# A change to a kernel

A Trainium2 kernel in raw Bass. Each change is traced through the code before it is run; then its result is given, and at the end why.

## The inputs

From the reference program:

~~~python
D_MODEL = 1024
BATCH = 1
SEQ = 256
DEPTH = 2
CHUNK = 64
EPS = 1e-6
N_A = DEPTH // 2
N_B = DEPTH - N_A
A_CHUNK = 128
A_DFF = 2 * D_MODEL
A_GROUPS = 8
A_GROUP_DIM = A_DFF // A_GROUPS
B_HEADS = 16
B_HEAD_DIM = D_MODEL // B_HEADS
N_LEFT_CHUNKS = 8
BAND = (N_LEFT_CHUNKS + 1) * CHUNK
MAX_REL = 256
ATTN_SCALE = B_HEAD_DIM ** -0.5
NEG_INF = -1e30
FFN_HIDDEN = -(-8 * D_MODEL // (3 * 256)) * 256
DEPTH_2 = 1
MEM_LEN = 256
HEAD_DIM = 64
NSA_HEADS = 8
NSA_KV_HEADS = 2
NSA_GROUP = NSA_HEADS // NSA_KV_HEADS
SB_HEADS = 8
MIX_WIDTH = (NSA_HEADS + SB_HEADS) * HEAD_DIM
CMP_LEN = 32
CMP_STRIDE = 16
CMP_HIDDEN = 256
SEL_BLOCK = 64
SEL_TOPK = 16
WINDOW = 512
Q_BLOCK = 128
ROT_DIM = HEAD_DIM // 4
ROPE_THETA = 500000.0
MEM_HEADS = 4
D_FF = 2816
NORM_EPS = 1e-6
NEG = -1e30
FORCE_SCORE = 1e4
KV_W = NSA_KV_HEADS * HEAD_DIM
IN_COLS = sum(IN_SPLITS)
_drawn_inputs = setup_inputs
def setup_inputs(seed=0):
    out = dict(first_inputs(seed))
    for name, value in second_inputs(seed + 1).items():
        if name != "x":
            out[name + "_2"] = value
    return out
def setup_inputs(seed=0):
    import zlib
    import numpy as np
    out = dict(_drawn_inputs(seed))
    spreads = {}
    factors = {'a_sgu_norm': 5.47,
     'kv_norm': 8.0,
     'b_norm': 8.0,
     'b_rel_bias': 5.303,
     'ffn_norm': 2.988,
     'nsa_q_norm_2': 8.0,
     'nsa_kc_norm_2': 8.0,
     'nsa_ks_norm_2': 8.0,
     'nsa_kw_norm_2': 8.0,
     'cmp_pos_k_2': 8.0,
     'cmp_pos_v_2': 3.128,
     'mem_x_norm_2': 8.0,
     'mem_kv_norm_2': 8.0,
     'mem_q_norm_2': 8.0,
     'mem_k_norm_2': 8.0,
     'ffn2_norm_2': 3.257}
    for name, (base, spread) in spreads.items():
        noise = np.random.default_rng([zlib.crc32(name.encode()), seed]).standard_normal(out[name].shape)
        drawn = base * np.exp(spread * noise) if base else spread * noise
        out[name] = __import__('jax').numpy.asarray(drawn.astype(out[name].dtype))
    for name, factor in factors.items():
        out[name] = (out[name] * factor).astype(out[name].dtype)
    return out
~~~

## The kernel

This version passes the check below. Parts that the changes do not touch are left out, as marked.

~~~python
from collections import deque
from contextlib import ExitStack
import concourse.bass as bass
import numpy as np
from concourse import mybir
ACT = mybir.ActivationFunctionType
ALU = mybir.AluOpType
AX = mybir.AxisListType
F32 = mybir.dt.float32
F32R = mybir.dt.float32r
I32 = mybir.dt.int32
D = 1024
# ... lines 13 to 23 left out
class Queues:
# ... lines 25 to 28 left out
    def put(self, eng, fn, after=(), signal=True):
# ... lines 30 to 35 left out
    def pe(self, fn, after=(), signal=False):
        return self.put("pe", fn, after, signal)
    def act(self, fn, after=()):
        return self.put("act", fn, after)
    def dve(self, fn, after=()):
        return self.put("dve", fn, after)
    def pool(self, fn, after=()):
        before = [(self.sem["pool"], self.n["pool"], "pool")] if self.n["pool"] else []
        return self.put("pool", fn, [*after, *before])
    def dma(self, fn, sem, value, after=()):
        self.q["sp"].append((tuple(after), fn, sem, 16))
        return (sem, value, sem.name)
    def now(self):
        return [(self.sem[e], n, e) for e, n in self.n.items() if n]
    def run(self, eng, e):
        seen = {}
        for after, fn, sem, inc in self.q[eng]:
            for s, value, key in after:
                if seen.get(key, 0) < value:
# ... lines 55 to 61 left out
class Weights:
    def __init__(self, Q, raw, raw_sem, half_sem, slots, units):
        self.Q, self.raw, self.raw_sem, self.half_sem, self.units = Q, raw, raw_sem, half_sem, units
        self.free = deque((s, ()) for s in slots)
# ... lines 66 to 74 left out
    def load(self):
# ... lines 76 to 89 left out
        dst = self.raw[r][:, 1024 * half:1024 * half + cols]
        self.loaded[i] = self.Q.dma(lambda e: e.dma_start(dst, ap), sem, value, after)
# ... lines 92 to 94 left out
    def slot(self):
        for f in self.free:
# ... lines 97 to 103 left out
    def begin(self):
# ... lines 105 to 108 left out
        self.free.remove(f)
# ... lines 110 to 113 left out
        t_hi = self.Q.act(lambda e: e.activation(hi[:, 0:cols], raw, ACT.Copy), [self.loaded[i], *last_use])
        self.begun.append((i, f, t_hi))
        return True
    def end(self):
        if not self.begun:
            return
        i, f, t_hi = self.begun.popleft()
        cols = self.units[i][1]
        raw = self.raw_of(i)
        (hi, lo), last_use = f
        t_lo = self.Q.dve(
            lambda e: e.tensor_tensor(lo[:, 0:cols], raw, hi[:, 0:cols].bitcast(F32), ALU.subtract),
            [self.loaded[i], *last_use, t_hi],
        )
        n, half = self.place[i]
        self.raw_read[n % NRAW] += [t_hi, t_lo]
        self.ready.append((hi, lo, (t_hi, t_lo), f[0], cols))
        if i >= HALVES or half:
            self.load()
    def take(self):
        if not self.ready and not self.begun:
            self.begin()
        if not self.ready:
            self.end()
        return self.ready.popleft()
    def release(self, unit, last_use):
        self.free.append((unit[3], (last_use,)))
    def give(self, slot, last_use):
        self.extra = slot
        self.free.append((slot, tuple(last_use)))
    def lend(self):
        slot, last_use = self.free.popleft()
        return slot, last_use
    def withdraw(self):
        f = next(f for f in self.free if f[0] is self.extra)
        self.free.remove(f)
        return list(f[1])
def block(nc, io, out, upto=99):
    ctx = ExitStack()
    sem = lambda name: ctx.enter_context(nc.semaphore(name))
    Q = Queues(sem)
    base = 16512
    K = 1024
# ... lines 157 to 167 left out
    off += 8 * K
    xT = (at("xThi", [128, 8, 256], F32R, off), at("xTlo", [128, 8, 256], F32R, off + 8 * K))
    off += 16 * K
    junk = at("junk", [128, D], F32, off)
    tmp = [at(f"tmp{h}", [128, 4, 128], F32, off + 4 * K + 2 * K * h) for h in range(2)]
    off += 8 * K
    ident = at("ident", [128, 128], F32, off)
    iota_t = at("iota_t", [128, 128], I32, off + 512)
    gains = at("gains", [128, 88], F32, off + 1024)
    stats = at("stats", [128, 608], F32, off + 1376)
    bsp = at("bsp", [128, 8], F32, off + 3808)
    off += 3840
    slot5 = off
    slot(5, off)
    own = off + 16 * K
    END = 229368 - base
    PS = [ctx.enter_context(nc.psum_tensor(f"ps{i}", [128, 512], F32)) for i in range(8)]
# ... lines 185 to 190 stand in the diff
        assert n_stat[0] <= 608
        return stats[:, n_stat[0] - n:n_stat[0]]
    def flat(a):
        return a[:, :, :].rearrange("p a b -> p (a b)")
    def half_of(parts, t):
        return [a[:, :, 128 * t:128 * t + 128] for a in parts]
    t_iota = Q.pool(lambda e: e.iota(iota_t[:, :], [[1, 128]], base=0, channel_multiplier=-1))
    t_ident = Q.pool(lambda e: e.tensor_scalar(ident[:, :], iota_t[:, :], 0.0, None, op0=ALU.is_equal), [t_iota])
    mhalf = stat()
    t_mhalf = Q.pool(lambda e: e.memset(mhalf, -0.5))
    first_use = stat()
    Q.act(lambda e: e.activation(first_use, mhalf, ACT.Gelu), [t_mhalf])
    def load(dst, src, name, after=()):
        s = sem("ld_" + name)
        return Q.dma(lambda e: e.dma_start(dst, src), s, 16, after)
    xin = io["x"].rearrange("(t p) d -> t p d", p=128)
    def load_x(t, h):
# ... lines 208 to 247 left out
    W = Weights(Q, raw, [sem(f"raw{i}") for i in range(NRAW)], [sem(f"raw_half{i}") for i in range(HALVES // 2)], slots[:5], units)
# ... lines 249 to 253 left out
    def mm(ps, w, m, start, stop, after=(), signal=False):
        return Q.pe(lambda e: e.matmul(ps, w, m, start=start, stop=stop), after, signal)
    def three(ps, a, b, start, stop, after=(), signal=False):
        mm(ps, a[0], b[0], start, False, after)
        mm(ps, a[0], b[1], False, False)
        return mm(ps, a[1], b[0], False, stop, signal=signal)
    def transposes(bank, srcs, after):
        tok = None
# ... lines 262 to 271 left out
    def square_sum(src, cols, after):
        ss = stat()
        tok = Q.act(lambda e: e.activation(junk[:, 0:cols], src, ACT.Square, accum_out=ss), [*after, *junk_free])
# ... lines 275 to 285 left out
    def scaled_half(t, h, bank, t_t, g, t_g, parts, free):
        hi, lo = (a[:, 4 * h:4 * h + 4, 128 * t:128 * t + 128] for a in parts)
# ... lines 288 to 293 left out
        ps_free[bank] = [t_m]
        yield
        t_hi = Q.act(lambda e: e.activation(hi, tmp[h][:, :, :], ACT.Copy), [t_m, *free])
        yield
        t_lo = Q.dve(lambda e: e.tensor_tensor(lo, tmp[h][:, :, :], hi.bitcast(F32), ALU.subtract), [t_m, t_hi, *free])
        tmp_free[h] = [t_lo]
        return [t_hi, t_lo]
    def scaled_steps(t, banks, t_t, g, t_g, parts, free):
        halves = [scaled_half(t, h, banks[h], t_t[h], g, t_g, parts, free) for h in range(2)]
        for s in halves:
            next(s)
        ready = []
        for s in halves:
            yield
            next(s)
# ... lines 309 to 313 left out
    def residual_half(t, h, t_d, bank, factor):
        xs = x[t][:, 512 * h:512 * h + 512]
        ps = PS[bank][:, :]
        if factor == 1.0:
            tok = Q.dve(lambda e: e.tensor_tensor(xs, ps, xs, ALU.add), [t_d, t_x[t][h]])
        else:
            tok = Q.dve(lambda e: e.scalar_tensor_tensor(out=xs, in0=ps, scalar=factor, in1=xs, op0=ALU.mult, op1=ALU.add), [t_d, t_x[t][h]])
        ps_free[bank] = [tok]
        t_x[t][h] = tok
    def residual(t, t_d, banks, factor):
        for h in range(2):
            residual_half(t, h, t_d[h], banks[h], factor)
    def project(bank, parts, ready, pair, cols=512, kts=range(8), last=False):
        ps = PS[bank][:, 0:cols]
        n = pair[0][4] // cols
        for kt in kts:
# ... lines 330 to 336 left out
            done_with = last and kt % n == n - 1
            tok = three(ps, [a[:, kt, :] for a in parts], b, kt == 0, kt == 7, after, kt == 7 or done_with)
# ... lines 339 to 341 left out
    def project_T(bank, parts, ready, pair, cols, first, n):
        for i in range(n):
            ps = PS[bank][:, 256 * i:256 * i + 256]
            for kt in range(8):
                u = pair[kt // 4]
                c = cols * (kt % 4) + first + 128 * i
# ... lines 348 to 350 left out
                tok = three(ps, [u[p][:, c:c + 128] for p in range(2)], [a[:, kt, :] for a in parts], kt == 0, kt == 7, after, i == n - 1 and kt == 7)
# ... lines 352 to 354 left out
    def project_steps(bank, parts, ready, pair, cols=512, n=2):
        for kt in range(0, 8, n):
            if kt:
                yield
            tok = project(bank, parts, ready, pair, cols, range(kt, kt + n))
        return tok
    def now(steps):
        while True:
            try:
                next(steps)
            except StopIteration as stop:
                return stop.value
    def ahead(steps, n):
        for _ in range(n):
            next(steps, None)
    def down_bank(h, bank, hT, t_h, us, kts, first, last):
        for i, kt in enumerate(kts):
            u = us[kt // 2]
            b = [u[p][:, D * (kt % 2) + 512 * h:D * (kt % 2) + 512 * h + 512] for p in range(2)]
            after = [*t_h, *(ps_free[bank] if first else ())] if i == 0 else []
            if i == 0 or kt % 2 == 0:
                after += [*u[2]]
            tok = three(PS[bank][:, :], [a[:, kt, :] for a in hT], b, first and i == 0, last and i == len(kts) - 1, after, i == len(kts) - 1)
        return tok
    def down(banks, hT, t_h, us, kts, first, last):
        return [down_bank(h, banks[h], hT, t_h, us, kts, first, last) for h in range(2)]
    def sums_of_x1(banks, hT, t_h, us, kts, first, done_with, at_last=None):
        n = len(kts) // 2
        down_bank(0, banks[0], hT, t_h, us, kts[:n], first, False)
        yield
        toks = [down_bank(0, banks[0], hT, t_h, us, kts[n:], False, True)]
# ... lines 386 to 388 left out
        toks.append(down_bank(1, banks[1], hT, t_h, us, kts, first, True))
        drop(done_with, toks[1])
        return toks
    class End:
        def __init__(self, t_d0, tail, banks, factor, spare=DB[0], long=False):
            self.t_d0, self.tail, self.banks, self.factor, self.spare, self.long = t_d0, tail, banks, factor, spare, long
    def norm_of(t, t_turned):
        return rms(t)
    def enter(end, wants, first, norm=norm_of):
        banks = XB, end.spare
        ready, r = [[], []], [None, None]
        residual(0, end.t_d0, end.banks[0], end.factor)
# ... lines 401 to 406 left out
        else:
# ... lines 408 to 415 left out
            residual(1, t_d, end.banks[1], end.factor)
        r[0] = norm(0, t_t[0][1])
        if end.long:
            first(range(0, 2), *r[0], ready[0][0])
            t_d = now(end.tail)
            residual(1, t_d, end.banks[1], end.factor)
            first(range(2, 4), *r[0], ready[0][0])
        else:
            first(range(0, 4), *r[0], ready[0][0])
        t_t.append(turn_x(1, banks[1]))
        ready[1].append(scaled_xT(1, banks[1], t_t[1], *wants(1)))
        first(range(4, 8), *r[0], ready[0][0])
        r[1] = norm(1, t_t[1][1])
        return [(*r[t], ready[t]) for t in range(2)], banks, t_t
    def split_evac(ps, dst, after, free):
        hi, lo = dst
        t_hi = Q.act(lambda e: e.activation(hi, ps, ACT.Copy), [*after, *free])
        t_lo = Q.dve(lambda e: e.tensor_tensor(lo, ps, hi.bitcast(F32), ALU.subtract), [*after, *free, t_hi])
        return [t_hi, t_lo]
# ... lines 435 to 452 left out
    def gmlp():
# ... lines 454 to 479 left out
        ub_free, ssv, t_v, t_wsp = [[], []], [None, None], [None, None], [None, None]
        def spatial_weights(t):
# ... lines 482 to 484 left out
            t_hi = Q.act(lambda e: e.activation(hi, junk[:, :], ACT.Copy), [t_m])
            t_lo = Q.dve(lambda e: e.tensor_tensor(lo, junk[:, :], hi.bitcast(F32), ALU.subtract), [t_m, t_hi])
            junk_free[:] = [t_lo]
            return [t_hi, t_lo]
        def warm(n):
            for _ in range(n):
                mm(PS[7][:, 0:128], ident[:, :], ident[:, :], True, True, [t_ident])
# ... lines 492 to 505 left out
        pair = [W.take(), W.take()]
        project(GB[0], half_of(xT, 0), ready, pair, 512, range(4))
        t_t = turn_x(1, DB[0])
        pair += [W.take(), W.take()]
        t_p0 = [project(GB[0], half_of(xT, 0), ready, pair, 512, range(4, 8))]
        ready = scaled_xT(1, DB[0], t_t, gain(0), t_gain, xT, [])
        pr.append((*rms(1), ready))
        t_p0.append(project(GB[1], half_of(xT, 1), ready, pair, last=True))
        W.begin()
        for c in range(4):
            if c:
                pair = [W.take(), W.take()]
            if c == 1:
# ... lines 519 to 521 left out
                t_gs.update({i: load_gs(i) for i in range(2)})
            for t in range(2):
                r, t_r, ready = pr[t]
                bank = GB[t]
                t_p = project(bank, half_of(xT, t), ready, pair, last=t) if c else t_p0[t]
# ... lines 527 to 533 left out
                t_hi = Q.act(lambda e, hi=hi, g=g: e.activation(hi, g, ACT.Copy), [t_g])
                ss, t_ss = square_sum(g, 512, [t_g])
                t_lo = Q.dve(lambda e, hi=hi, lo=lo, g=g: e.tensor_tensor(lo, g, hi.bitcast(F32), ALU.subtract), [t_g, t_hi])
                ub_free[t] = [t_lo, t_ss]
# ... lines 538 to 542 left out
                t_v[t] = [t_hi, t_lo]
# ... lines 544 to 553 left out
        def u_project(c, t, pair, t_gs):
            r, t_r, ready = pr[t]
            bank = GB[t]
            t_p = project(bank, half_of(xT, t), ready, pair, last=t)
            for g in range(2):
                vs = [a[:, 512 * c + 256 * g:512 * c + 256 * g + 256] for a in vparts[t]]
                t_sp = three(PS[sp_bank][:, 256 * g:256 * g + 256], [a[:, 2 * c + g, :] for a in wsp[t]], vs, True, True,
                             [*t_v[t], *t_wsp[t], *ps_free[sp_bank]] if g == 0 else (), g == 1)
# ... lines 562 to 564 left out
            t_m = Q.dve(lambda e: e.tensor_tensor(m, PS[sp_bank][:, :], gs[c % 2][:, :], ALU.mult), [t_sp, t_gs, *tmp_free[t]])
# ... lines 566 to 573 left out
        def u_turn(t, t_uv):
            t_t = transposes(turn_bank, [ub[t][:, 128 * i:128 * i + 128] for i in range(4)], [t_uv])
            ub_free[t] = [t_t]
            t_uvT[t] = split_evac(PS[turn_bank][:, :], [flat(a) for a in uvT[t]], [t_t], uvT_free[t])
            ps_free[turn_bank] = t_uvT[t]
        uv, t_d = [None, None], [None, None]
        for c in range(4):
            pair = [W.take(), W.take()]
            _, uv[0] = u_project(c, 0, pair, t_gs[c])
            W.end()
            if c > 0:
                u_turn(1, uv[1])
                dn = [W.take(), W.take()]
                t_d[0] = down(DB[0], uvT[0], t_uvT[0], dn, range(4), c == 1, False)
# ... lines 588 to 595 left out
            if c > 0:
                t_d[1] = down(DB[1], uvT[1], t_uvT[1], dn, range(4), c == 1, False)
# ... lines 598 to 601 left out
        xT_free[:] = [[t_p], [t_p]]
# ... lines 603 to 605 left out
        dn = [W.take(), W.take()]
        t_d0 = down(DB[0], uvT[0], t_uvT[0], dn, range(4), False, True)
        return End(t_d0, sums_of_x1(DB[1], uvT[1], t_uvT[1], dn, range(4), False, dn, W.end), DB, 1.0)
    def ffn(k, end, done, wants, factor, norm=norm_of, hook=None):
# ... lines 610 to 615 left out
        def gated(t, t_p, r, t_r):
            bank = GB[t]
            t_s = Q.act(lambda e: e.activation(sil[t][:, :], PS[bank][:, 0:256], ACT.Silu, scale=r), [t_p, t_r, *sil_free[t]])
            t_h = Q.dve(lambda e: e.scalar_tensor_tensor(out=hid[t][:, :], in0=PS[bank][:, 256:512], scalar=r, in1=sil[t][:, :], op0=ALU.mult, op1=ALU.mult),
# ... lines 620 to 623 left out
        def turn(t):
            t_t = transposes(XB[t], [hid[t][:, 128 * i:128 * i + 128] for i in range(2)], [t_hid[t]])
            hid_free[t] = [t_t]
            t_hT[t] = split_evac(PS[XB[t]][:, 0:256], [flat(a) for a in hT[t]], [t_t], hT_free[t])
            ps_free[XB[t]] = t_hT[t]
        pair = []
        def first(kts, r, t_r, ready):
            if kts[0] % 4 == 0:
                pair.append(W.take())
# ... lines 633 to 635 left out
        pr, _, _ = enter(end, wants, first, norm)
        for c in range(FFN_CHUNKS):
            if c > 0:
                pair = [W.take(), W.take()]
                gated(0, project(GB[0], half_of(xT, 0), pr[0][2][0], pair), *pr[0][:2])
                turn(1)
                dn = [W.take()]
                t_d[0] = down(DB[0], hT[0], t_hT[0], dn, range(2), c == 1, False)
# ... lines 644 to 647 left out
            t_p = project(GB[1], half_of(xT, 1), pr[1][2][0], pair, last=True)
# ... lines 649 to 653 left out
            if c > 0:
                t_d[1] = down(DB[1], hT[1], t_hT[1], dn, range(2), c == 1, False)
# ... lines 656 to 659 left out
        xT_free[:] = [[t_p], [t_p]]
# ... lines 661 to 663 left out
        dn = [W.take()]
        t_d0 = down(DB[0], hT[0], t_hT[0], dn, range(2), False, True)
        return End(t_d0, sums_of_x1(DB[1], hT[1], t_hT[1], dn, range(2), False, dn), DB, factor)
    def attention(end, done, done_own):
# ... lines 668 to 682 left out
        oT = (at("a_oThi", [128, 8, 256], F32R, o), at("a_oTlo", [128, 8, 256], F32R, o + 8 * K))
# ... lines 684 to 691 left out
        def load_bias(g):
            b = bias[g % 2]
            src = bass.AP(tensor=io["rel"].tensor, offset=513 * 4 * g + 129, ap=[[1, 128], [513, 4], [1, 256]])
            t = Q.dma(lambda e: e.dma_start(b[:, :, :], src), sem_b[g % 2], 16 * (g // 2 + 1), [*done, *bias_free[g % 2]])
# ... lines 696 to 698 left out
        def keep_v(g, t, t_p):
            bank = GB[t]
            t_e = Q.act(lambda e: e.activation(V[t][:, 512 * g:512 * g + 512], PS[bank][:, :], ACT.Copy, scale=pr[t][0]), [t_p, pr[t][1], *done])
# ... lines 702 to 705 left out
        def project_kq(g, what, pair, bank):
            dst, free, parts, scale = (kT, kT_free, xT, rb) if what == "k" else (qT, qT_free, qx, rb8)
            ready = [[*a, *b] for a, b in zip(*(p[2][what == "q"] for p in pr))]
            t_p = yield from project_T(bank, parts, ready, pair, 512, 256 * (g % 2), 2)
            d = dst[g % 2]
            t_e = Q.dve(lambda e: e.tensor_tensor(d[:, :, :], PS[bank][:, :].rearrange("p (a b) -> p a b", a=2),
                                                  scale[:, :].unsqueeze(1).to_broadcast([128, 2, 256]), ALU.mult), [t_p, *t_rb, *free[g % 2]])
# ... lines 713 to 718 left out
        def scores(g):
# ... lines 720 to 725 left out
            for i in range(0, 4, 2):
                mx = stat(4)
                for part in range(2):
                    for j in (i, i + 1):
# ... lines 730 to 733 left out
                        tok = mm(PS[bank][:, cols[part][0]], q, k, True, True, [t_kT[g], t_qT[g], *ps_free[bank]] if part == 0 else (), part == 1)
# ... lines 735 to 759 left out
        O_bank = 7
        t_o = {}
        def mix(g, fill):
            t_pt = {}
            def turn(j):
# ... lines 765 to 768 left out
                put = (lambda e: e.activation(flat(d), PS[bank][:, 0:384], ACT.Copy)) if j % 2 else (
                    lambda e: e.tensor_copy(flat(d), PS[bank][:, 0:384]))
                t_pt[j] = (Q.act if j % 2 else Q.dve)(put, [t_t, *PT_free[j % 2]])
                ps_free[bank] = [t_pt[j]]
            def pv(h):
                p = PT[h % 2]
                v = [V[t][:, 256 * g + 64 * h:256 * g + 64 * h + 64] for t in range(2)]
                ps = PS[O_bank][64 * (h % 2):64 * (h % 2) + 64, 256 * (h // 2):256 * (h // 2) + 256]
                mm(ps[:, 0:128], v[0], p[:, 2, :], True, True, [t_pt[h], t_V[0][g // 2], t_V[1][g // 2], *(ps_free[O_bank] if h == 0 else ())])
                mm(ps[:, 128:256], v[0], p[:, 0, :], True, False)
                tok = mm(ps[:, 128:256], v[1], p[:, 1, :], False, True, (), True)
# ... lines 780 to 793 left out
            t_o[g] = split_evac(PS[O_bank][:, :], [a[:, 2 * g:2 * g + 2, :].rearrange("p a b -> p (a b)") for a in oT], [tok], done)
            ps_free[O_bank] = t_o[g]
        def pair_of():
            return [W.take(), W.take()]
        pair_v = pair_of()
        def first(kts, r, t_r, ready):
            first.t_p = project(GB[0], half_of(xT, 0), ready, pair_v, 512, kts)
        W.begin()
        W.begin()
        pr, banks, t_t = enter(end, with_gain(1), first)
# ... lines 804 to 807 left out
        keep_v(0, 0, first.t_p)
# ... lines 809 to 827 left out
        def others():
            pk, pq = pair_k, pair_q
            for g in range(1, 4):
# ... lines 831 to 840 left out
                if g == 3:
                    W.give(slots[5], [t])
                    xT_free[:] = [[t], [t]]
                yield
            for u in range(2):
                for g0, g1 in ((0, 2), (2, 3)):
                    while len(wo) < g1:
                        wo.append(W.take())
                    for h in range(2):
                        for g in range(g0, g1):
                            t = down_bank(h, O_banks[u][h], half_of(oT, u), t_o[g], wo, range(2 * g, 2 * g + 2), g == 0, False)
                            if u and h:
                                W.release(wo[g], t)
                            yield
        wo = []
        O_banks = ((0, 1), (4, 5))
# ... lines 857 to 869 left out
        wo.append(W.take())
        W.pump(2)
        W.begin()
        t_d0 = [down_bank(h, O_banks[0][h], half_of(oT, 0), t_o[3], wo, range(6, 8), False, True) for h in range(2)]
        return End(t_d0, sums_of_x1(O_banks[1], half_of(oT, 1), t_o[3], wo, range(6, 8), False, wo[3:]), O_banks, 1.0, (6, 7))
# ... lines 875 to 953 left out
    def head_rms(a, n, scratch, after, rows=128, scratch_free=()):
# ... lines 955 to 960 left out
    def head_norm(a, n, g, t_g, scratch, after, rows=128, scratch_free=()):
# ... lines 962 to 966 left out
    def rope(a, n, cs, scratch, after, rows=128):
# ... lines 968 to 973 left out
    def gain_rows(dst, name, after):
        return load(dst, io[name].unsqueeze(0).to_broadcast([128, 64]), name, after)
    def mem_keys(done):
        t_g = gain_rows(M.gmk[:, :], "mem_k_norm", done)
        t_gq = gain_rows(M.gmq[:, :], "mem_q_norm", done)
        t_g = Q.pool(lambda e: e.tensor_tensor(M.gmk[:, :], M.gmk[:, :], M.gmq[:, :], ALU.mult), [t_g, t_gq])
# ... lines 980 to 990 left out
        pair = [W.take(), W.take()]
        t_n = []
        for t in range(2):
# ... lines 994 to 996 left out
            t_e = Q.act(lambda e, t=t, r=r, bank=bank: e.activation(M.kv[t][:, :], PS[bank][:, 0:256], ACT.Copy, scale=r), [t_p, t_r, *done])
            M.t_vm = Q.act(lambda e, t=t, r=r, bank=bank: e.activation(M.vm[t][:, :], PS[bank][:, 256:512], ACT.Copy, scale=r), [t_p, t_r, *done])
# ... lines 999 to 1011 left out
    def final_norm(done):
# ... lines 1013 to 1022 left out
        return norm, lambda t: (gg, t_gg, xT, xT_free[t])
    def mixer(end):
# ... lines 1025 to 1033 left out
        oT = (put("oThi", [128, 4, 256], F32R), put("oTlo", [128, 4, 256], F32R))
# ... lines 1035 to 1058 left out
        CA = put("CA", [128, 4, 128])
# ... lines 1060 to 1076 left out
        def pair_of():
            return [W.take(), W.take()]
        t_E1, t_E2, t_G, t_QK = [None] * 2, [None] * 2, [None] * 2, [[], []]
        pair = pair_of()
        def keep(t, dst, cols, t_p):
            bank = GB[t]
            r, t_r, _ = pr[t]
            tok = Q.act(lambda e: e.activation(dst, PS[bank][:, 0:cols], ACT.Copy, scale=r), [t_p, t_r, *done_own])
            ps_free[bank] = [tok]
            return tok
        def first(kts, r, t_r, ready):
            first.t_p = project(GB[0], half_of(xT, 0), ready, pair, 512, kts)
        t_CA = []
        def turn_c(t):
            bank = XB[t]
            twice = tmp[t][:, :, :].rearrange("p a (b d) -> p a b d", b=2)
            t_2 = Q.act(lambda e: e.activation(twice, E1[t][:, 0:256].rearrange("p (a d) -> p a d", a=4).unsqueeze(2).to_broadcast([128, 4, 2, 64]), ACT.Copy),
                        [t_E1[t], *tmp_free[t]])
# ... lines 1095 to 1098 left out
            for par in range(2):
                p = slice(64 * par, 64 * par + 64)
                tok = Q.act(lambda e, p=p, par=par: e.activation(CA[p, :, 64 * t:64 * t + 64], v[p, :, :, par], ACT.Copy), [t_t, *done_own])
            ps_free[bank] = [tok]
            t_CA.append(tok)
        def flat_blocks(kv):
            Ff = junk[:, 0:480].rearrange("p (j c) -> p j c", j=16)
            for h in range(2):
                src = bass.AP(tensor=CA[:, :, :].tensor, offset=CA[:, 2 * kv + h, :].offset, ap=[CA[:, :, :].ap[0], [1, 16], [8, 15]])
                t_f = Q.dve(lambda e, h=h, src=src: e.tensor_tensor(Ff[:, :, 15 * h:15 * h + 15], src, pe_[:, kv, :].unsqueeze(2).to_broadcast([128, 16, 15]), ALU.add),
                            [t_CA[0], t_CA[1], t_pe, *junk_free])
            hi, lo = F[kv]
            t_hi = Q.act(lambda e: e.activation(hi[:, :, :], Ff, ACT.Copy), [t_f, *done_mem])
            t_lo = Q.dve(lambda e: e.tensor_tensor(lo[:, :, :], Ff, hi[:, :, :].bitcast(F32), ALU.subtract), [t_f, t_hi, *done_mem])
            junk_free[:] = [t_lo]
            return [t_hi, t_lo]
# ... lines 1115 to 1126 left out
        def compress_out(kv, t_g, bank):
# ... lines 1128 to 1132 left out
            for i in range(2):
                tok = mm(PS[bank][0:30, 256:320], H1T[:, i, :], w2[:, kv, i, :], i == 0, i == 1, [t_e, t_w2] if i == 0 else (), i == 1)
# ... lines 1135 to 1149 left out
        def norm_qk(t):
# ... lines 1151 to 1153 left out
            junk_free[:] = [next(steps)]
# ... lines 1155 to 1159 left out
        def turn_qk(t):
# ... lines 1161 to 1163 left out
            t_qnT[t] = Q.act(lambda e: e.activation(qnT[:, :, cs], PS[XB[0]][:, :].rearrange("p (a b) -> p a b", a=4), ACT.Copy, scale=0.125), [t_t, *done_own])
            ps_free[XB[0]] = [t_qnT[t]]
            t_t = transposes(XB[1], [a[:, 8 + 2 * i:10 + 2 * i, :].rearrange("p h d -> p (h d)") for i in range(2)], t_QK[t])
            t_KT[t] = Q.act(lambda e: e.activation(KT[:, :, cs], PS[XB[1]][:, 0:256].rearrange("p (a b) -> p a b", a=2), ACT.Copy), [t_t, *done_own])
            ps_free[XB[1]] = [t_KT[t]]
        t_sT = {}
        def project_s(what, i, pair):
            bank = GB[i]
            dst, scale = (sT[0], rb8) if what == "q" else (sT[1], rb)
            ready = [[*a, *b] for a, b in zip(pr[0][2][0], pr[1][2][0])]
            t_p = yield from project_T(bank, xT, ready, pair, 512, 256 * i, 2)
            t_sT[what, i] = Q.dve(lambda e: e.tensor_tensor(dst[:, 2 * i:2 * i + 2, :], PS[bank][:, :].rearrange("p (a b) -> p a b", a=2),
# ... lines 1176 to 1178 left out
        t_SV = [None, None]
        def project_sv(t, pair):
            t_p = project(GB[t], half_of(xT, t), pr[t][2][0], pair)
            t_SV[t] = keep(t, SV[t][:, :], 512, t_p)
            return t_p
        def stick_scores(f, banks):
            zm = ZM[f]
            tok = [None, None]
            for j in range(2):
# ... lines 1188 to 1191 left out
                mm(ps[:, 0:256], k[:, 0:128], q[:, 0:256], True, True, deps)
                tok[j] = mm(ps[:, 256:384], k[:, 128:256], q[:, 128:256], True, True, (), True)
            return tok
        def stick_logs(f, banks, tok, free):
            zm = ZM[f]
            ev = []
            for j in range(2):
                ev.append(Q.dve(lambda e, j=j: e.tensor_tensor(zm[:, j, :], PS[banks[j]][:, 0:384], flat(M.strict), ALU.add), [tok[j], *M.t_const, *free]))
                ps_free[banks[j]] = [ev[-1]]
            z, e_ = flat(zm), flat(L[f])
            return Q.act(lambda e: e.activation(e_, z, ACT.Abs), [*ev, *lent[1]])
        t_L, t_a = [None] * 4, {}
        def stick_softplus(fs, t_a):
            for func, scale, bias in ((ACT.Exp, -1.0, 0.0), (ACT.Ln, 1.0, 1.0)):
                for f in fs:
                    e_ = flat(L[f])
                    t_a[f] = Q.act(lambda e, e_=e_, func=func, scale=scale, bias=bias: e.activation(e_, e_, func, scale=scale, bias=bias), [t_a[f]])
            yield
# ... lines 1210 to 1216 stand in the diff
        def nsa_scores(f, j, turn=None):
            mx, nm, sm, rc = stat(6), stat(6), stat(6), stat(6)
            p = slice(64 * j, 64 * j + 64)
            for n, (cs, bk, ps_, tq, what) in enumerate(pieces):
                q = qnT[p, f, 128 * tq:128 * tq + 128]
                k = kcT[p, 0:30] if what == "c" else KT[p, int(what == "w"), 0:128 * tq + 128]
                tok = mm(PS[S_bank[bk]][:, ps_], q, k, True, True, [*ps_free[S_bank[0]], *ps_free[S_bank[1]], *t_qnT, *t_KT, t_kcT] if n == 0 else (), n == 5)
            if turn:
                nsa_turn(*turn)
            for n, (cs, bk, ps_, tq, what) in enumerate(pieces):
                mask = M.cmask[:, tq, j, :] if what == "c" else M.causal[:, 128 * (1 - tq):256]
                t_a = Q.dve(lambda e, n=n, cs=cs, bk=bk, ps_=ps_, mask=mask: e.tensor_tensor_reduce(
                    SB_[j][:, cs], PS[S_bank[bk]][:, ps_], mask, 1.0, -3.0e38, ALU.add, ALU.max, mx[:, n:n + 1]), [tok, *M.t_const, *sb_free[j]])
            ps_free[S_bank[0]] = ps_free[S_bank[1]] = [t_a]
            t_n = Q.dve(lambda e: e.tensor_scalar(nm, mx, -1.0, 1e29, op0=ALU.mult, op1=ALU.min), [t_a])
            for n, (cs, *_) in enumerate(pieces):
                t_e = Q.act(lambda e, n=n, cs=cs: e.activation(
# ... lines 1234 to 1241 left out
                    tok = Q.dve(lambda e, n=n, cs=cs: e.tensor_scalar(SB_[j][:, cs], SB_[j][:, cs], rc[:, n:n + 1], None, op0=ALU.mult), [t])
                t_w[f, j] = tok
            return weights
        t_pt = [None, None]
        def nsa_turn(f, j):
            b0, b1 = XB
            a = SB_[j]
            t_0 = transposes(b0, [a[:, 128 * i:128 * i + 128] for i in range(4)], [t_w[f, j]])
            t_1 = transposes(b1, [a[:, 512:640], a[:, 640:768]], [t_w[f, j]])
            for i, c in enumerate((768, 800)):
                t_1 = Q.pe(lambda e, i=i, c=c: e.transpose(PS[b1][0:30, 256 + 128 * i:384 + 128 * i], a[:, c:c + 30], ident[:, :]), (), i == 1)
            sb_free[j] = [t_1]
            d = PT[j]
            e0 = Q.act(lambda e: e.activation(d[:, 0:512], PS[b0][:, :], ACT.Copy), [t_0, *PT_free[j]])
            ps_free[b0] = [e0]
            e1 = Q.act(lambda e: e.activation(d[:, 512:768], PS[b1][:, 0:256], ACT.Copy), [t_1, *PT_free[j]])
            e2 = Q.act(lambda e: e.activation(d[0:30, 768:1024], PS[b1][0:30, 256:512], ACT.Copy), [t_1, *PT_free[j]])
# ... lines 1259 to 1281 stand in the diff
                ps, l = PS[C_bank[j]], L[f][:, j, :]
                mm(ps[:, 0:128], M.tri[:, :], l[:, 0:128], True, True, [t_L[f], *M.t_const, *ps_free[C_bank[j]]])
                mm(ps[:, 256:384], M.tri[:, :], l[:, 256:384], True, True)
                mm(ps[:, 128:256], M.tri[:, :], l[:, 128:256], True, False)
                tok[j] = mm(ps[:, 128:256], M.ones[:, :], l[:, 256:384], False, True, (), True)
            for j in range(2):
                t_E = Q.dve(lambda e, j=j: e.tensor_tensor(ZM[f][:, j, :], ZM[f][:, j, :], PS[C_bank[j]][:, 0:384], ALU.subtract), [tok[j]])
                ps_free[C_bank[j]] = [t_E]
            return Q.act(lambda e: e.activation(flat(L[f]), flat(ZM[f]), ACT.Exp), [t_E])
# ... lines 1291 to 1301 stand in the diff
        pr, _, _ = enter(end, with_gain(6), first)
        done_mem = Q.now()
        done_mem += W.withdraw()
        W.end()
        t_rb = rms_rows(rb, rb8, [p[0] for p in pr], [p[1] for p in pr], done_own, (6, 7))
        ahead(t_rb, 1)
        W.end()
        t_E1[0] = keep(0, E1[0][:, :], 512, first.t_p)
        c = [turn_c(0), turn_c(1)]
        next(c[0])
        t_p = project(GB[1], half_of(xT, 1), pr[1][2][0], pair)
        drop(pair, t_p)
        t_E1[1] = keep(1, E1[1][:, :], 512, t_p)
        next(c[1])
        W.pump(2)
        pair = pair_of()
        for t in range(2):
            t_p = project(GB[t], half_of(xT, t), pr[t][2][0], pair)
# ... lines 1320 to 1322 left out
            t_q = Q.act(lambda e, q=q, r=r, bank=GB[t]: e.activation(q, PS[bank][:, :].rearrange("p (k f d) -> p k f d", k=2, f=4), ACT.Copy, scale=r),
                        [t_p, t_r, *done_mem])
            ps_free[GB[t]] = [t_q]
            t_s = Q.act(lambda e, t=t: e.activation(QK[t][:, 8:10, :].rearrange("p h d -> p (h d)"), E1[t][:, 256:384], ACT.Copy), [t_E1[t], *done_mem])
# ... lines 1327 to 1332 left out
        for t in range(2):
            t_p = project(GB[t], half_of(xT, t), pr[t][2][0], pair, 280)
            t_E2[t] = keep(t, E2[t][:, :], 280, t_p)
            if not t:
                W.pump(1)
            t_QK[t].append(Q.act(lambda e, t=t: e.activation(QK[t][:, 10:12, :].rearrange("p h d -> p (h d)"), E2[t][:, 0:128], ACT.Copy), [t_E2[t], *done_mem]))
# ... lines 1339 to 1342 left out
        next(n[0])
        pair = pair_of()
        now(project_s("k", 0, pair))
        next(n[1])
# ... lines 1347 to 1349 left out
        t_g = compress_hidden(0, t_F[0], DB[0][0])
        W.begin()
        pair = [W.take()]
# ... lines 1353 to 1355 left out
        next(kc)
        now(n[0])
        W.end()
        pair.append(W.take())
# ... lines 1360 to 1362 left out
        next(key)
# ... lines 1364 to 1366 left out
        o = next(a for s, a in zip(slots, slot_at) if s is lent[0])
        L = [put(f"L{f}", [128, 2, 384]) for f in range(4)]
# ... lines 1369 to 1383 left out
        next(vc)
# ... lines 1385 to 1388 left out
        t_v = Q.dve(lambda e: e.tensor_copy(vcmp[:, :], vc[0]), [vc[1], *done_own])
        ps_free[XB[0]] = [t_v]
        W.end()
        done_c = Q.now()
        sb_free, PT_free = [done_c, done_c], [done_c, done_c]
        for t in range(2):
            g = G[:, t, :]
            tok = Q.act(lambda e, t=t, g=g: e.activation(g, E2[t][:, 256:280], ACT.Exp, scale=-1.0), [t_E2[t], *done_own])
            tok = Q.dve(lambda e, g=g: e.tensor_scalar(g, g, 1e38, 1.0, op0=ALU.min, op1=ALU.add), [tok])
            t_G[t] = Q.dve(lambda e, g=g: e.reciprocal(g, g), [tok])
        logs = stick_softplus(range(4), t_a)
        next(logs)
        ws = [nsa_scores(0, 0)]
        pair = pair_of()
        project_sv(0, pair)
        ws.append(nsa_scores(0, 1))
        now(logs)
        ws[0]()
        t_p = project_sv(1, pair)
        drop(pair, t_p)
        xT_free[:] = [[t_p], [t_p]]
        oS = [a[:, 4:8, :] for a in xT]
        wo = {}
# ... lines 1412 to 1418 stand in the diff
        def out_bank(*args):
# ... lines 1420 to 1429 stand in the diff
                nsa_turn(f, 0)
                W.begin()
                out_bank(0, 1, range(0, 2), True, False)
                W.end()
            t_A = stick_sums(f)
            nsa_turn(f, 1)
# ... lines 1436 to 1441 stand in the diff
                for h in range(2):
                    out_bank(0, h, [2], False, False)
# ... lines 1444 to 1451 stand in the diff
        def tail():
            for i, fs in enumerate((range(0, 2), range(2, 4))):
                for h in range(2):
                    t = yield from out_steps(1, h, fs, i == 0, i == 1)
                    if i:
                        t_d1.append(t)
                    if h:
                        drop([wo[i], wo[2 + i]], t)
                        if i:
                            W.give(slots[5], [t])
                            xT_free[1] = [t]
                    yield
        xT_free[0] = [t_d0[1]]
        W.pump(1)
        return t_d0, tail(), t_d1
    def to_mem(t_d0, rest, t_d1):
        o = M.fixed
        def put(name, shape, dt=F32):
# ... lines 1470 to 1478 left out
        oT = (put("oThi", [128, 2, 256], F32R), put("oTlo", [128, 2, 256], F32R))
        assert o <= END
        done = Q.now()
        g, t_g, parts, _ = with_gain(7)(0)
        t_q, t_e, r_q, t_w, t_o = ([None, None] for _ in range(5))
        PT_free = [done, done]
        def queries(t, r, t_r, ready):
            bank = 0
            t_p = project(bank, half_of(xT, t), ready, wq, 256)
            xT_free[t] = [t_p]
            t_e[t] = Q.act(lambda e: e.activation(q[t][:, :, :].rearrange("p h d -> p (h d)"), PS[bank][:, 0:256], ACT.Copy, scale=r), [t_p, t_r, *done])
# ... lines 1490 to 1495 left out
        def turn_q(t, bank):
            t_t = transposes(bank, [q[t][:, 2 * i:2 * i + 2, :].rearrange("p h d -> p (h d)") for i in range(2)], [t_e[t]])
            t_q[t] = Q.act(lambda e: e.activation(qT[:, :, 128 * t:128 * t + 128], PS[bank][:, 0:256].rearrange("p (a b) -> p a b", a=2), ACT.Copy, scale=0.125), [t_t, *done])
            ps_free[bank] = [t_q[t]]
        def scores(t, banks):
            mx, nm, sm, rc = stat(4), stat(4), stat(4), stat(4)
            t_s = {}
            for j in range(4):
                p = slice(64 * (j % 2), 64 * (j % 2) + 64)
                bank = banks[j % 2]
                t_s[j % 2] = mm(PS[bank][:, 256 * (j // 2):256 * (j // 2) + 256], qT[p, j // 2, 128 * t:128 * t + 128], M.kmT[p, j // 2, :], True, True,
# ... lines 1507 to 1511 left out
            t_m = Q.dve(lambda e: e.tensor_tensor(nm, mx, r, ALU.mult), [t_m, t_r])
# ... lines 1513 to 1520 left out
            t_w[t] = [Q.dve(lambda e, f=f: e.tensor_tensor(sb[t][:, 2 * f:2 * f + 2, :], sb[t][:, 2 * f:2 * f + 2, :],
                                                           rc[:, 2 * f:2 * f + 2].unsqueeze(2).to_broadcast([128, 2, 256]), ALU.mult), [t_c]) for f in range(2)]
        def turn_p(t, banks):
            t_pt = []
            for f in range(2):
                bank = banks[f]
                t_t = transposes(bank, [sb[t][:, 2 * f + i // 2, 128 * (i % 2):128 * (i % 2) + 128] for i in range(4)], [t_w[t][f]])
                t_pt.append(Q.act(lambda e, f=f, bank=bank: e.activation(flat(PT[f]), PS[bank][:, :], ACT.Copy), [t_t, *PT_free[f]]))
                ps_free[bank] = [t_pt[f]]
            return t_pt
        def mix(t, t_pt, bank):
            for f in range(2):
                for j in range(2):
                    h = 2 * f + j
                    ps = PS[bank][64 * j:64 * j + 64, 128 * f:128 * f + 128]
                    for i in range(2):
                        tok = mm(ps, M.vm[i][:, 64 * h:64 * h + 64], PT[f][:, 2 * j + i, :], i == 0, i == 1,
                                 [t_pt[f], M.t_vm, *(ps_free[bank] if h == 0 else ())] if i == 0 and j == 0 else (), i == 1)
# ... lines 1539 to 1545 stand in the diff
        r = rms(0)
        ahead(rest, 2)
        wq = [W.take()]
        W.begin()
        W.end()
        queries(0, *r, ready)
        ahead(rest, 1)
# ... lines 1553 to 1559 stand in the diff
        halves = []
# ... lines 1561 to 1567 stand in the diff
            next(halves[h])
            if not h:
                next(s[0])
            next(halves[h])
        ready.append(now(halves[1]))
        now(s[0])
        r = rms(1)
        W.begin()
        W.end()
        queries(1, *r, ready)
        t_pt = turn_p(0, XB)
        turn_q(1, 1)
        mix(0, t_pt, DB[0][0])
        wo = [W.take()]
        next(s[1])
        t_d0 = down(XB, half_of(oT, 0), t_o[0], wo, range(2), True, True)
        next(s[1])
        def tail():
            now(s[1])
            yield
            t_pt = turn_p(1, DB[1])
            yield
            mix(1, t_pt, 1)
# ... lines 1591 to 1593 left out
            t_d = down(DB[1], half_of(oT, 1), t_o[1], wo, range(2), True, True)
            drop(wo, t_d[1])
            return t_d
        return End(t_d0, tail(), (XB, DB[1]), 1.0, DB[0], True)
    def with_gain(g):
        return lambda t: (gain(g), t_gain, xT, xT_free[t])
    end = gmlp()
    done = Q.now()
    end = ffn(0, end, done, with_gain(3), 1.0)
    if upto > 1:
        end = attention(end, done, Q.now())
        done = Q.now()
        end = ffn(1, end, done, with_gain(4), 1.0)
    if upto > 2:
        own_memory()
        norm, wants = final_norm(done)
        steps, consts = mem_keys(done), mixer_constants(done)
        def beside(c):
            if c == 0:
                ahead(consts, 1)
            if c == MEM_CHUNK:
                W.pump(2)
            if 1 <= c <= MEM_CHUNK or c == MEM_CHUNK + 2:
                ahead(steps, 1)
            if c == MEM_CHUNK + 4:
                ahead(consts, 1)
# ... lines 1620 to 1626 stand in the diff
    if upto > 4:
        end = to_mem(t_d0, steps, t_d1)
    if upto > 5:
        end = ffn(3, end, Q.now(), with_gain(9), 0.5)
    residual(0, end.t_d0, end.banks[0], end.factor)
    residual(1, now(end.tail) or t_d1, end.banks[1], end.factor)
    oout = out.rearrange("(t p) d -> t p d", p=128)
    fin = []
    for t in range(2):
        for h in range(2):
            cs = slice(512 * h, 512 * h + 512)
            fin.append(Q.dma(lambda e, t=t, cs=cs: e.dma_start(oout[t][:, cs], x[t][:, cs]), sem(f"st{t}{h}"), 16, [t_x[t][h]]))
    Q.q["sp"].append((tuple(fin), None, None, 0))
    with nc.Block() as blk:
        @blk.sync
        def _(e):
            Q.run("sp", e)
        @blk.tensor
# ... lines 1645 to 1709 left out
def kernel(**inputs):
# ... lines 1711 to 1715 left out
    io = {n[3:]: nc.dram_tensor(n, v.shape, _mybir.dt.from_np(v.dtype), kind="ExternalInput").ap() for n, v in arrays.items()}
# ... lines 1717 to 1719 left out
~~~

## The check

Each version is built for the chip and then run in the instruction-level simulator with its race detector on. The run must end, and the outputs must be finite and agree with the reference within bounds. A version can fail by a data race, a semaphore race, a deadlock, NaN or inf, wrong values, a read of memory that it has not written, or a refusal by the build. The simulator fills memory that was never written with NaN and refuses most reads of bytes that still belong to an earlier tile.

## Change 1, to the kernel above

~~~diff
--- before.py
+++ after.py
@@ -185,6 +185,7 @@
     ps_free = [()] * 8
     junk_free, tmp_free, xT_free = [], [[], []], [[], []]
     GB, XB, DB = (0, 1), (2, 3), ((4, 5), (6, 7))
+    MB = ((1, 5), (6, 7))
     n_stat = [0]
     def stat(n=1):
         n_stat[0] += n
@@ -1210,7 +1211,7 @@
             for f in fs:
                 z, e_ = flat(ZM[f]), flat(L[f])
                 t_L[f] = Q.dve(lambda e, z=z, e_=e_: e.scalar_tensor_tensor(out=e_, in0=z, scalar=0.0, in1=e_, op0=ALU.max, op1=ALU.add), [t_a[f]])
-        O_banks, S_bank, C_bank = (0, 1), (4, 5), (6, 7)
+        O_bank, S_bank, C_bank = 0, (4, 5), (6, 7)
         pieces = [(slice(768, 798), 1, slice(256, 286), 0, "c"), (slice(512, 640), 1, slice(0, 128), 0, "s"), (slice(640, 768), 1, slice(128, 256), 0, "w"),
                   (slice(800, 830), 1, slice(288, 318), 1, "c"), (slice(0, 256), 0, slice(0, 256), 1, "s"), (slice(256, 512), 0, slice(256, 512), 1, "w")]
         t_w = {}
@@ -1259,23 +1260,28 @@
             ps_free[b1] = [e2]
             t_pt[j] = [e0, e1, e2]
         t_o = {}
-        def out_of(ps, which, f, tok, free):
-            t_o[which, f] = split_evac(ps, [a[:, f, :] for a in (oT, oS)[which]], [tok], free)
-            ps_free[O_banks[which]] = t_o[which, f]
+        def keep_out(f, tok):
+            dst = [[a[:, f, :] for a in parts] for parts in (oT, oS)]
+            src = [PS[O_bank][:, 256 * i:256 * i + 256] for i in range(2)]
+            free = done_c, xT_free[0]
+            t_hi = [Q.act(lambda e, i=i: e.activation(dst[i][0], src[i], ACT.Copy), [tok, *free[i]]) for i in range(2)]
+            for i in range(2):
+                t_lo = Q.dve(lambda e, i=i: e.tensor_tensor(dst[i][1], src[i], dst[i][0].bitcast(F32), ALU.subtract), [tok, *t_hi, *free[i]])
+                t_o[i, f] = [t_hi[i], t_lo]
+            ps_free[O_bank] = [*t_o[0, f], *t_o[1, f]]
         def nsa_mix(f, t_v):
             for j in range(2):
                 d = PT[j]
                 vs = [E1[t][:, 384 + 64 * j:448 + 64 * j] for t in range(2)]
                 vw = [E2[t][:, 128 + 64 * j:192 + 64 * j] for t in range(2)]
-                ps = PS[O_banks[0]][64 * j:64 * j + 64, 0:256]
+                ps = PS[O_bank][64 * j:64 * j + 64, 0:256]
                 steps = [[(vs[0], d[:, 512:640]), (vw[0], d[:, 640:768]), (vcmp[:, :], d[0:30, 768:896])],
                          [(vs[0], d[:, 0:128]), (vs[1], d[:, 128:256]), (vw[0], d[:, 256:384]), (vw[1], d[:, 384:512]), (vcmp[:, :], d[0:30, 896:1024])]]
                 for t in range(2):
                     for i, (w, m) in enumerate(steps[t]):
                         tok = mm(ps[:, 128 * t:128 * t + 128], w, m, i == 0, i == len(steps[t]) - 1,
-                                 [*t_pt[j], *t_E1, *t_E2, t_v, *ps_free[O_banks[0]]] if t == 0 and i == 0 else (), t == 1 and i == 4)
+                                 [*t_pt[j], *t_E1, *t_E2, t_v, *ps_free[O_bank]] if t == 0 and i == 0 else (), t == 1 and i == 4)
                 PT_free[j] = [tok]
-            out_of(PS[O_banks[0]][:, 0:256], 0, f, tok, done_c)
         def stick_sums(f):
             tok = [None, None]
             for j in range(2):
@@ -1291,11 +1297,10 @@
         def stick_mix(f, t_A):
             for j in range(2):
                 v = [SV[t][:, 64 * (2 * f + j):64 * (2 * f + j) + 64] for t in range(2)]
-                ps, a = PS[O_banks[1]][64 * j:64 * j + 64, 0:256], L[f][:, j, :]
-                mm(ps[:, 0:128], v[0], a[:, 0:128], True, True, [t_A, *t_SV, *ps_free[O_banks[1]]])
+                ps, a = PS[O_bank][64 * j:64 * j + 64, 256:512], L[f][:, j, :]
+                mm(ps[:, 0:128], v[0], a[:, 0:128], True, True, [t_A, *t_SV])
                 mm(ps[:, 128:256], v[0], a[:, 128:256], True, False)
                 tok = mm(ps[:, 128:256], v[1], a[:, 256:384], False, True, (), True)
-            out_of(PS[O_banks[1]][:, 0:256], 1, f, tok, xT_free[0])
             return tok
         W.begin()
         W.begin()
@@ -1412,7 +1417,7 @@
         def out_steps(t, h, fs, first, last):
             for which, parts in ((0, oT), (1, oS)):
                 lhs = [a[:, :, 128 * t:128 * t + 128] for a in parts]
-                tok = down_bank(h, DB[t][h], lhs, t_o[which, fs[-1]], [wo.get(2 * which + i) for i in range(2)], fs, first and which == 0, last and which == 1)
+                tok = down_bank(h, MB[t][h], lhs, t_o[which, fs[-1]], [wo.get(2 * which + i) for i in range(2)], fs, first and which == 0, last and which == 1)
                 if which == 0:
                     yield
             return tok
@@ -1420,10 +1425,6 @@
             return now(out_steps(*args))
         ws[1]()
         for f in range(4):
-            if f == 3:
-                wo.update({i: W.take() for i in (0, 2)})
-                W.end()
-                out_bank(0, 0, range(0, 2), True, False)
             if f < 3:
                 ws = [nsa_scores(f + 1, 0, (f, 0))]
             else:
@@ -1436,6 +1437,10 @@
             W.begin()
             if f < 3:
                 ws[0]()
+                if f == 2:
+                    wo.update({i: W.take() for i in (0, 2)})
+                    early = out_steps(0, 0, range(0, 2), True, False)
+                    next(early)
                 ws.append(nsa_scores(f + 1, 1))
             else:
                 wo.update({i: W.take() for i in (1, 3)})
@@ -1444,8 +1449,11 @@
             W.end()
             if f < 3:
                 ws[1]()
+            if f == 2:
+                now(early)
             nsa_mix(f, t_v)
             tok = stick_mix(f, t_A)
+            keep_out(f, tok)
         W.free.append((lent[0], (tok,)))
         t_d0 = [out_bank(0, h, [3], False, True) for h in range(2)]
         t_d1 = []
@@ -1539,7 +1547,7 @@
                 PT_free[f] = [tok]
             t_o[t] = split_evac(PS[bank][:, 0:256].rearrange("p (a b) -> p a b", a=2), half_of(oT, t), [tok], done)
             ps_free[bank] = t_o[t]
-        residual(0, t_d0, DB[0], 1.0)
+        residual(0, t_d0, MB[0], 1.0)
         ahead(rest, 2)
         t_t = turn_x(0, XB)
         ready = scaled_xT(0, XB, t_t, g, t_g, parts, xT_free[0])
@@ -1553,7 +1561,7 @@
         turn_q(0, 1)
         W.begin()
         ahead(rest, 1)
-        residual_half(1, 0, t_d1[0], DB[1][0], 1.0)
+        residual_half(1, 0, t_d1[0], MB[1][0], 1.0)
         s = [scores(0, XB), scores(1, DB[1])]
         next(s[0])
         ahead(rest, 1)
@@ -1561,7 +1569,7 @@
         for h in range(2):
             if h:
                 ahead(rest, 1)
-                residual_half(1, 1, t_d1[1], DB[1][1], 1.0)
+                residual_half(1, 1, t_d1[1], MB[1][1], 1.0)
                 ready = [now(halves[0])]
             t_t = turn_half(x[1], h, DB[0][h], [t_x[1][h]])
             halves.append(scaled_half(1, h, DB[0][h], t_t, g, t_g, parts, xT_free[1] if h else []))
@@ -1620,7 +1628,7 @@
         end = ffn(2, end, Q.now(), wants, 0.5, norm, beside)
     if upto > 3:
         t_d0, steps, t_d1 = mixer(end)
-        end = End(t_d0, None, DB, 1.0)
+        end = End(t_d0, None, MB, 1.0)
         if upto == 4:
             now(steps)
             end.tail = iter(())
~~~

### Trace

1. The hunks, in order.
- `MB = ((1, 5), (6, 7))`: new banks for the mixer's output sums.
- `O_banks (0, 1)` becomes `O_bank = 0`.
- `out_of` becomes `keep_out(f, tok)`: two ScalarE and two VectorE reads of bank 0; sets `t_o[0, f]`, `t_o[1, f]`, `ps_free[0]`.
- `nsa_mix`: bank 0, columns 0:256; its evacuation goes.
- `stick_mix`: bank 0, columns 256:512; its `ps_free` wait and evacuation go.
- `out_steps`: `DB[t][h]` becomes `MB[t][h]`. Only (t=0, h=0) moves, bank 4 to bank 1.
- Loop: the `f == 3` block (takes of `wo[0]`, `wo[2]`, one `W.end()`, first sum) goes; the takes and the generator `early` enter at f=2; `keep_out` ends each trip.
- `to_mem`, `End`: residuals read `MB`.

2. Do matmuls write bank 0 while it is being read? In trip f the first matmul of `nsa_mix` (j=0, t=0, i=0) waits on `*ps_free[O_bank]`, which for f=1..3 holds both `t_hi` and both `t_lo` of trip f-1. At f=0 it holds the earlier user's token, as before. `stick_mix` lost its own wait but is issued after `nsa_mix`; the Trainium skill, "TensorE: Matmul & The Clock Gate", states that matmuls start and finish in program order, so that first wait covers it. `keep_out` waits on `tok`, the last matmul of `stick_mix`, issued with signal `True`; by the same order all `nsa_mix` writes have finished.

3. Do ScalarE and VectorE meet in bank 0? Each `t_lo` waits on `*t_hi`, the list of both copies, so no VectorE read starts before both ScalarE reads end. The two subtractions write different tensors (`oT` lo, `oS` lo), each has one PSUM input, and `dst` is rebuilt per call with `i` bound by default argument. `free[1]` is `xT_free[0]`, set to `[t_p]` before the loop, guarding the overwrite of `xT[:, 4:8]`.

4. Does one group's `start` clear another's bits in bank 0? The Trainium skill, "PSUM — Partial Sum Buffer", states that a first matmul clears the bits, not the data, over the bank on the quadrants it writes. All `nsa_mix` groups are complete before `stick_mix` starts. In `stick_mix` columns 256:384 are a single matmul, and 384:512 start and finish with nothing between. The data in 0:256 survives to the evacuation.

5. Is bank 1 free at f=2, and left alone while the long group is open? Its earlier use as `O_banks[1]` is gone. `down_bank` with `first` true at i=0 waits on `ps_free[1]`, last set by `keep(1, SV[1], ...)` in `project_sv`. The group runs: f=2 `next(early)` (oT, kt 0,1, start), `now(early)` (oS, kt 0,1), f=3 `out_bank(0, 0, [2], False, False)`, then `out_bank(0, 0, [3], False, True)`. In between, `nsa_scores` uses 4 and 5, `nsa_turn` 2 and 3, `stick_sums` 6 and 7, the mixes 0. Nothing printed in the loop names bank 1. Bank 5 is started at f=3 as before.

6. Are the operands of `early` written? `fs[-1]` is 1, so it waits on `t_o[0, 1]` and later `t_o[1, 1]`, set by `keep_out(1, ...)` at the end of f=1. The kt=0 slices come from `keep_out(0, ...)`: trip 1's matmuls waited on those tokens through `ps_free[0]`, and `t_o[·, 1]` follows those matmuls, so the chain holds. `us[kt // 2]` is index 0 of `[wo.get(0), wo.get(1)]`, then of `[wo.get(2), wo.get(3)]`: both filled, and `after += [*u[2]]` waits on the split. Can queues lock? The early matmuls wait on ACT and DVE work issued earlier in program text only.

7. Do the earlier takes disturb the weights? `take` pops `ready` in order, and no other take lies between f=2 and the old place, so `wo[0]`, `wo[2]`, `wo[1]`, `wo[3]` get the same units. Counting printed calls in the loop, assuming each `begin` finds a slot: f=0 and f=1 each give one `begin` and one `end`, two units ready; the f=2 takes pop them; the f=2 `begin` unit is ended after. At f=3 the `begin`/`end` around `out_bank(0, 1, ...)` readies another, and the takes for 1 and 3 pop both. The removed `W.end()` emits nothing when `begun` is empty; were a unit begun, `take` calls `end` itself when `ready` is empty. A take frees no slot, so slot supply is unchanged. The bodies of `slot`, `begin`, `load` and `pump` are left out.

8. Bank 1 in `to_mem`. `residual(0, t_d0, MB[0], 1.0)` reads bank 1 after `t_d0[0]` and sets `ps_free[1] = [tok]`. Next comes `turn_q(0, 1)`, transposes into bank 1. Does it wait for that read? The body of `transposes` is partly left out, so the printed chain is traced: its `after` is `t_e[0]`, which follows the `queries` projection, which waits on `ready` from `scaled_xT`, built from the turn of `x[0]`, which is the residual's output. The residual therefore ends before bank 1 is rewritten. `turn_q(1, 1)` and `mix(1, t_pt, 1)` come later on that chain.

9. Bank 0 in `to_mem`. `queries` projects into bank 0, now last read by `keep_out(3, ...)`. The waits of `project` are left out; independently, the kt=3 output matmuls wait on `t_o[0, 3]` and `t_o[1, 3]` and precede it on PE, so both reads are done.

10. Bank 4. Formerly read by the residual, it is now last read by the masks in `nsa_scores(3, 1)`, which set `ps_free[4]`. Its next printed writer is `turn_half(x[1], 0, DB[0][0], ...)`, whose body is not printed; `t_a` feeds the weights `t_w[3, 1]`, on which `nsa_turn(3, 1)` waits earlier on PE, so the read is long over. `MB[1]` equals `DB[1]`, so the t=1 residuals are unchanged. The following `End` from `to_mem` has its own banks. No SBUF space or semaphore is added.

11. Weighing. No fault was followed to a failure. The riskiest new access is `stick_mix` writing bank 0 with no `ps_free` wait; it is closed by `*ps_free[O_bank]` on the first matmul of `nsa_mix` and matmul order. The shared-bank reads are closed by `*t_hi`. What remains is the unprinted weight bookkeeping after the lost `W.end()`. The forecast is that the version passes.

Verdict before the run: it passes the check (chance of passing: 85 in 100).

### Result

The version passed the check.

## Why change 1 passed

A near version failed with a data race:

~~~text
PsumBankConflict: PSUM bank conflict (core 0): DVE READ(ps0) and the earlier Activation READ(ps0) both use PSUM bank 0, partitions 0-31, and nothing orders them: the earlier instruction is Activation instruction #514 and engine DVE is only synchronized with Activation instructions through #513.
Prior Instruction I-8445 : ACT Activation out=[dt.float32r@xThi_64_set+1024:[[2048, 128], [1, 256]]] in=[dt.float32@ps0_set+256:[[512, 128], [1, 256]], 0, 1, 0] func=ActivationFunctionType.Copy  update:S[done_act]++1
[cut]
~~~

From that version to this one:

~~~diff
--- before.py
+++ after.py
@@ -1262,6 +1262,11 @@
         t_o = {}
         def keep_out(f, tok):
-            for which, parts, free in ((0, oT, done_c), (1, oS, xT_free[0])):
-                t_o[which, f] = split_evac(PS[O_bank][:, 256 * which:256 * which + 256], [a[:, f, :] for a in parts], [tok], free)
+            dst = [[a[:, f, :] for a in parts] for parts in (oT, oS)]
+            src = [PS[O_bank][:, 256 * i:256 * i + 256] for i in range(2)]
+            free = done_c, xT_free[0]
+            t_hi = [Q.act(lambda e, i=i: e.activation(dst[i][0], src[i], ACT.Copy), [tok, *free[i]]) for i in range(2)]
+            for i in range(2):
+                t_lo = Q.dve(lambda e, i=i: e.tensor_tensor(dst[i][1], src[i], dst[i][0].bitcast(F32), ALU.subtract), [tok, *t_hi, *free[i]])
+                t_o[i, f] = [t_hi[i], t_lo]
             ps_free[O_bank] = [*t_o[0, f], *t_o[1, f]]
         def nsa_mix(f, t_v):
~~~

The weakest place was the evacuation of bank 0, which now holds both results: `nsa_mix` in columns 0:256 and `stick_mix` in 256:512. The deciding rule is in the Trainium skill, "PSUM — Partial Sum Buffer": two engines on the same bank and 32-partition quadrant at once collide, reads against reads included, even on disjoint columns.

The near version called `split_evac` once per half. Of the two copies, each subtraction waited only on its own `t_hi`, so the VectorE read of columns 0:256 could run beside the ScalarE copy of columns 256:512. The message agrees with the page. The prior instruction I-8445 reads `ps0_set+256` into `xThi`, which is the `oS` copy. DVE is synchronized through #513, likely the `oT` copy, but not #514. The DVE read is likely the `oT` subtraction; the message is cut before naming it.

In this version both copies are issued first and each `t_lo` waits on `[tok, *t_hi, *free[i]]`, the whole list. ScalarE has left bank 0 before VectorE enters it. `split_evac` was safe in the kernel before the change because the two halves sat in banks 0 and 1, one call per bank. The pass is the simulator's; a chip run is not run.

The trace in hindsight. The forecast was right. Step 3 decided it, by noting that each `t_lo` waits on `*t_hi`, both copies; step 11 ranked the `stick_mix` write above it as the riskiest access. Step 7 rested on an assumption, that each `begin` finds a slot, and on the bodies of `slot`, `begin`, `load` and `pump`, which are left out in part or, for `pump`, whole; the pass settles, for this simulator run, that the earlier takes and the dropped `W.end()` leave the weights right. Steps 8, 9 and 10 met left-out waits in `transposes`, `project` and `turn_half`, and step 8's chain also ran through the unprinted `turn_x` and `scaled_xT`; the race detector raised nothing there.

To carry over. When two results are moved into one PSUM bank and evacuated by both ScalarE and VectorE, check that every read by one engine is ordered against all reads of that bank by the other, since disjoint columns in the same quadrant still collide.
